# A change to a kernel

A Trainium2 kernel in raw Bass. Each change is traced through the code before it is run; then its result is given, and at the end why.

## The inputs

From the reference program:

~~~python
D_MODEL = 2048
BATCH = 1
SEQ = 512
DEPTH = 1
CHUNK = 64
HEAD_DIM = 64
EPS = 1e-5
A_Q_HEADS = 16
A_KV_HEADS = 4
A_GROUP = A_Q_HEADS // A_KV_HEADS
A_WINDOW = 128
A_PREV_CHUNKS = A_WINDOW // CHUNK - 1
A_WIDTH = A_Q_HEADS * HEAD_DIM
A_KV_WIDTH = A_KV_HEADS * HEAD_DIM
B_HEADS = 16
B_PREV_CHUNKS = 8
B_REL_CLIP = 256
B_WIDTH = B_HEADS * HEAD_DIM
IN_WIDTH = A_WIDTH + 2 * A_KV_WIDTH + 3 * B_WIDTH
D_FF = 4 * D_MODEL
NEG_INF = -1e30
kernel_name = "gated_chunk_hybrid_swa_relbias_encoder"
_drawn_inputs = setup_inputs
def setup_inputs(seed: int = 0) -> dict:
    key = jax.random.key(seed)
    ks = jax.random.split(key, 16)
    f32 = jnp.float32
    def w(k, shape, fan_in):
        return jax.random.normal(k, shape, f32) * (fan_in ** -0.5)
    return {
        "x": jax.random.normal(ks[0], (BATCH, SEQ, D_MODEL), f32),
        "norm_mix_g": 1.0 + 0.05 * jax.random.normal(ks[1], (DEPTH, D_MODEL), f32),
        "w_in": w(ks[2], (DEPTH, D_MODEL, IN_WIDTH), D_MODEL),
        "a_sinks": 0.5 * jax.random.normal(ks[3], (DEPTH, A_KV_HEADS, A_GROUP), f32),
        "b_rel_bias": 0.1 * jax.random.normal(ks[4], (DEPTH, B_HEADS, 2 * B_REL_CLIP + 1), f32),
        "w_branch_a": w(ks[5], (DEPTH, A_WIDTH, D_MODEL), A_WIDTH),
        "w_branch_b": w(ks[6], (DEPTH, B_WIDTH, D_MODEL), B_WIDTH),
        "w_gate": w(ks[7], (DEPTH, D_MODEL, 2 * D_MODEL), D_MODEL),
        "w_out": w(ks[8], (DEPTH, D_MODEL, D_MODEL), D_MODEL),
        "norm_mlp_g": 1.0 + 0.05 * jax.random.normal(ks[9], (DEPTH, D_MODEL), f32),
        "w_mlp_in": w(ks[10], (DEPTH, D_MODEL, D_FF), D_MODEL),
        "w_mlp_out": w(ks[11], (DEPTH, D_FF, D_MODEL), D_FF),
        "norm_final_g": 1.0 + 0.05 * jax.random.normal(ks[12], (D_MODEL,), f32),
    }
def setup_inputs(seed=0):
    import zlib
    import numpy as np
    out = dict(_drawn_inputs(seed))
    spreads = {}
    factors = {'norm_mix_g': 4.055, 'a_sinks': 52.776, 'b_rel_bias': 8.0, 'norm_mlp_g': 2.921}
    for name, (base, spread) in spreads.items():
        noise = np.random.default_rng([zlib.crc32(name.encode()), seed]).standard_normal(out[name].shape)
        drawn = base * np.exp(spread * noise) if base else spread * noise
        out[name] = __import__('jax').numpy.asarray(drawn.astype(out[name].dtype))
    for name, factor in factors.items():
        out[name] = (out[name] * factor).astype(out[name].dtype)
    return out
~~~

## The kernel

This version passes the check below. Parts that the changes do not touch are left out, as marked.

~~~python
from contextlib import ExitStack
import numpy as np
import concourse.bass as bass
from concourse import mybir
F32 = mybir.dt.float32
F32R = mybir.dt.float32r
ALU = mybir.AluOpType
ACT = mybir.ActivationFunctionType
AX = mybir.AxisListType
P = 128
D = 2048
SEQ = 512
CHUNK = 64
DH = 64
A_HEADS, A_KV, B_HEADS = 16, 4, 16
HEADS = A_HEADS + B_HEADS
A_WIDTH, A_KVW, B_WIDTH = A_HEADS * DH, A_KV * DH, B_HEADS * DH
REL = 256
D_FF = 4 * D
EPS = 1e-5
MASKED = -1e30
LOWEST = -3.0e38
KB = D // P
TT = SEQ // P
CB = 256
KU = 4
QC = 512
LAND, SPLIT = 4, 2
KP = KB // 2
FORMS = 7
SUBS = D_FF // CB
UP_UNITS = 4 * SUBS
IN_TURN = ((0, 0), (0, 1), (1, 0), (1, 1), (0, 2), (0, 3), (1, 2), (1, 3))
UP_ORDER = (list(IN_TURN) + [(s, v) for s in range(2, SUBS - 2) for v in range(4)]
            + [(SUBS - 2 + s, v) for s, v in IN_TURN])
UP_END = len(IN_TURN)
UP_FORM = (0, 3, 5, 1, 4, 2, 6)
CHUNKS = SUBS // 4
STEPS = 2 * CHUNKS
PIECES = 2 * FORMS
RING, RAW_SLOTS, FORM_SLOTS = 4, 12, 10
QUARTERS = (0, 2, 1, 3)
BLOCK_OF, SUM_OF = {0: 0, 3: 3, 5: 2}, {1: 0, 4: 1, 2: 2, 6: 3}
FORM_ORDER = (6, 1, 4, 0, 2, 3, 5)
FORMS_AT = {7: (6,), 8: (1,), 10: (4,), 11: (0,), 12: (2,), 13: (3, 5)}
# ... lines 46 to 52 stand in the diff
COL0 = {("q", "a"): 0, ("k", "a"): A_WIDTH, ("v", "a"): A_WIDTH + A_KVW,
        ("q", "b"): A_WIDTH + 2 * A_KVW, ("k", "b"): A_WIDTH + 2 * A_KVW + B_WIDTH,
        ("v", "b"): A_WIDTH + 2 * A_KVW + 2 * B_WIDTH}
UNITS1 = KU * len(BLOCKS)
SCORES_AT = [13 + 2 * k for k in range(16)] + [46, 48, 51, 53, 56, 59, 62, 65, 68, 71, 74, 76, 78, 81, 83, 85]
TURN_AT = [n + 1 for n in SCORES_AT]
PV_AT = [n + 2 for n in SCORES_AT]
PV_AT[28] = 81
def block_no(kind, mixer, index):
    return BLOCKS.index((kind, mixer, index))
def ready_count(c):
    return sum(kind != "g" for kind, _, _ in BLOCKS[:c + 1])
def slot_of(mixer, g):
    return 1 if mixer == "a" else g % 2
def up_place(s, v):
    return UP_ORDER.index((s, v))
def summed_in_dram(n):
    return n < UP_END or n >= UP_UNITS - UP_END
def up_landings(n):
    return 16 * sum(2 if summed_in_dram(k) else 1 for k in range(n % 3, n + 1, 3))
def form_places():
    now, spare, places = list(range(FORMS)), list(range(FORMS, FORM_SLOTS)), []
    for _ in range(CHUNKS):
        places.append(now)
        now, spare = [spare[0], now[0], now[1], spare[1], now[2], now[3], spare[2]], now[4:]
    return places
def form_count(c, f):
    return FORMS * c + (FORM_ORDER.index(f) if c else f) + 1
def head_tiles(h):
    if h < A_HEADS:
        places = ((4, 0), (4, P), (5, 0), (5, 2 * P))
        return [(max(0, t * P - CHUNK), P + CHUNK * (t > 0), *places[t], 2 * P * t - (P - CHUNK) * (t > 0))
                for t in range(TT)]
    out, at = [], 0
    for t in range(TT):
        n = (t + 1) * P
        out.append((0, n, *((4, 0), (4, P), (5, 0), (6, 0))[t], at))
        at += n
    return out
def turned_keys(h, t):
    return P * (1 + (t > 0)) if h < A_HEADS else P * (t + 1)
def bank_end(h, t):
    tiles = head_tiles(h)
    return max(i for i in range(TT) if tiles[i][2] == tiles[t][2]) + 1
PV_BANK = 7
PROBS = sum(n for _, n, _, _, _ in head_tiles(HEADS - 1))
def build(nc, x, w_in, a_sinks, b_rel_bias, w_branch_a, w_branch_b, w_gate, w_out,
          norm_final_g, x_features, norm_gains, identity_in, alibi_in, up_units, up_ends, down_blocks, out):
    rel_rows = nc.dram_tensor("rel_rows", (B_HEADS, REL_ROW), F32, kind="Internal").ap()
    hidden_rows = nc.dram_tensor("hidden_rows", (CHUNKS, 4, P, 4, CB), F32, kind="Internal").ap()
# ... lines 103 to 111 left out
    with ExitStack() as ctx:
# ... lines 113 to 193 left out
        token_block = sb("token_block", [P, 4, CB], F32, down_phase)
# ... lines 195 to 218 left out
        raw_form = [raw_forms[:, k, 0] for k in range(FORMS)] + [raw_form7[:, 0], raw_form8[:, 0], raw_form9[:, 0]]
        places = form_places()
# ... lines 221 to 246 left out
        def block_parts(c):
            kind, mixer, i = BLOCKS[c]
# ... lines 249 to 322 left out
        up_used = sem("up_used")
# ... lines 324 to 328 left out
        blocks_landed = [sem(f"blocks_landed{k}") for k in range(4)]
        block_summed = sem("block_summed")
# ... lines 331 to 337 left out
        piece_used = sem("piece_used")
# ... lines 339 to 349 left out
        N_BLOCKS1 = len(BLOCKS)
# ... lines 351 to 368 left out
        def _(sp):
# ... lines 370 to 392 left out
            for c, (kind, mixer, i) in enumerate(BLOCKS):
# ... lines 394 to 447 left out
            for n, (s, v) in enumerate(UP_ORDER):
                if n < 2:
                    sp.wait_ge(unit_lo, 4 * B4 - 2 + 2 * n)
                elif n == 2:
# ... lines 452 to 456 left out
                if summed_in_dram(n):
                    end = int(n >= UP_END)
                    if n in (0, UP_UNITS - UP_END):
                        sp.wait_ge(totals_added, 16 * 4 * (end + 1))
                    sums = up_totals[end, :, :, n - end * (UP_UNITS - UP_END), :]
                    sp.dma_start(up_raw[n % 3][:, 4:8, :], sums.rearrange("b p n -> p b n"))\
                        .then_inc(up_landed[n % 3], 16)
                if n >= 6 and UP_ORDER[n - 6][1] == 3 and UP_ORDER[n - 6][0] < SUBS - 2:
                    store_hidden(UP_ORDER[n - 6][0])
# ... lines 466 to 469 left out
            def load_hidden(c, b, dst):
                sp.dma_start(dst, hidden_rows[c, b]).then_inc(blocks_landed[b], 16)
            sp.wait_ge(up_used, UP_UNITS - 4)
            sp.wait_ge(hidden_stored, 16 * 4)
            load_hidden(0, 2, token_block[:])
            load_hidden(0, 3, raw_form[places[0][6]])
            load_hidden(0, 0, raw_form[places[0][0]])
            load_hidden(0, 1, raw_form[places[0][3]])
            sp.wait_ge(up_lo_done, UP_UNITS - 1)
# ... lines 479 to 481 left out
            sp.wait_ge(up_lo_done, UP_UNITS)
            load_raw(2)
            load_raw(3)
            sp.wait_ge(up_used, UP_UNITS)
            for i in range(4, 8):
                load_raw(i)
            store_hidden(SUBS - 2)
# ... lines 489 to 492 left out
            store_hidden(SUBS - 1)
            for i in range(RAW_SLOTS, PIECES * STEPS):
# ... lines 495 to 497 left out
                if m % 2 == 1 and m < STEPS - 1 and p == 2:
                    c = m // 2 + 1
                    sp.wait_ge(hidden_stored, 16 * (4 * c + 4) if c > 1 else 16 * SUBS)
                    sp.wait_ge(block_summed, 4 * c)
                    load_hidden(c, 2, token_block[:])
                    if c > 1:
                        sp.wait_ge(piece_used, PIECES * 2 * (c - 1))
                    load_hidden(c, 3, raw_form[places[c][6]])
                    load_hidden(c, 0, raw_form[places[c][0]])
                    load_hidden(c, 1, raw_form[places[c][3]])
# ... lines 508 to 514 left out
        def _(act):
# ... lines 516 to 520 left out
            def norm_block(i):
                if i == 0:
                    act.wait_ge(x_start_landed, 16)
                elif i == 2 or i % 4 == 0:
# ... lines 525 to 533 left out
            def evacuate(c):
                kind, mixer, i = BLOCKS[c]
# ... lines 536 to 544 left out
                elif mixer == "b" and i:
# ... lines 546 to 660 left out
                    split(b + 2, 3)
                split(i * PER2 + (B2 + PER2), 0)
                split(i * PER2 + (B2 + PER2), 1)
                gates(1, 1, i * 2 + 3)
            def merged_part(nb):
                act.wait_ge(merged, nb + 1)
                nc.scalar.activation(xn_hi[:, 2 * nb:2 * nb + 2, :], feat[:, 2 * nb:2 * nb + 2, :], ACT.Copy)\
                    .then_inc(merged_hi, 1)
            merged_part(0)
            split(B2_END, 2)
            merged_part(1)
            split(B2_END, 3)
            merged_part(2)
            for u in range(4):
                split(B2_END + 1, u)
                merged_part(3 + u)
            def form_high(kp):
                act.wait_ge(form_summed, 4 if kp < 4 else 8 if kp < 6 else 11)
                nc.scalar.activation(form_hi[kp], form_raw[kp][:, 0:FORMS, :], ACT.Copy).then_inc(form_hi_done, 1)
            for i in range(4):
                for u in range(8):
                    split(B3 + 2 * i + u // 4, u % 4)
                    if i == 0 and u == 1:
                        merged_part(NBR - 1)
                    if i == 3 and u >= 2 and u < 6:
                        form_high(u - 2)
            def up_high(n):
                if summed_in_dram(n):
                    act.wait_ge(up_landed[n % 3], up_landings(n))
                else:
                    act.wait_ge(up_summed, 3 * (n - UP_END) + 3)
                if n == 0:
                    act.wait_ge(unit_used, 4 * (B3 + 6) + 4)
                elif n == 1:
                    act.wait_ge(unit_used, 4 * B4)
                else:
                    act.wait_ge(up_used, n - 1)
                nc.scalar.activation(up_hi[n % 2], up_raw[n % 3][:, 1:8, :], ACT.Copy).then_inc(up_hi_done, 1)
            def first_product(s):
                act.wait_ge(up_used, up_place(s, 3) + 1)
                if s >= 2:
                    act.wait_ge(mixed, 5 * (s - 2) + 1)
                nc.scalar.activation(first_term[:, s % 2, :], up_products(s, 0, 1)[:, 0, :], ACT.Copy)\
                    .then_inc(first_copied, 1)
            def sum_squares(k):
                act.wait_ge(tile_added, 4 * TT)
                if k:
                    act.wait_ge(squared, SQUARED_X + k)
                t, q = k % TT, k // TT
# ... lines 710 to 722 stand in the diff
                    act.wait_ge(blocks_landed[(0, 1, 3)[f // 3]], 16 * (c + 1))
                else:
                    act.wait_ge(block_summed, 4 * c + {1: 1, 2: 2, 4: 3, 5: 4}[f])
                k = places[c][f]
                nc.scalar.activation(split_form[k][:, 1], raw_form[k], ACT.Copy).then_inc(split_form_hi, 1)
            def piece_high(i):
                act.wait_ge(down_landed[i % RAW_SLOTS], 16 * (i // RAW_SLOTS) + 16)
                if i == 0:
                    act.wait_ge(up_used, UP_UNITS - 1)
                elif i < RING:
                    act.wait_ge(up_used, UP_UNITS)
                else:
                    act.wait_ge(piece_used, i - RING + 1)
                nc.scalar.activation(ring[i % RING][:, 0, :], raw_of(i), ACT.Copy).then_inc(piece_hi, 1)
            def final_squares(q, t, k):
                if k >= 4:
                    act.wait_ge(squared, SQUARED_X + SQUARED_H + k - 3)
                nc.scalar.activation(unused_down[:, k % 4, :], x_tok[:, t, q * QC:(q + 1) * QC], ACT.Square,
# ... lines 741 to 752 stand in the diff
                if m == STEPS - 1 and p >= 3 and p < 7:
                    if p == 3:
                        act.wait_ge(evacuated, PIECES * (STEPS - 1))
                    for k in (2 * p - 6, 2 * p - 5):
                        final_squares((0, 2)[k // 4], k % 4, k)
                if m == STEPS - 1 and p == 12:
                    act.wait_ge(evacuated, PIECES * m + 8)
                    final_squares(1, 0, 8)
                    final_squares(1, 1, 9)
            ends = PIECES * (STEPS - 1)
            nc.scalar.activation(root_ahead[:], scale[:, 0, 0:1], ACT.Sqrt)
            act.wait_ge(evacuated, ends + 10)
            final_squares(3, 2, 10)
            final_squares(3, 3, 11)
            act.wait_ge(evacuated, ends + 11)
            final_squares(3, 0, 12)
            act.wait_ge(evacuated, ends + 12)
            final_squares(3, 1, 13)
            def final_scale(t0, group, left):
                roots(t0, t0 + 2, 2 + group)
                act.wait_ge(inverse_ready, 2 + group)
                act.wait_ge(gained, 3 + group)
                for t in (t0, t0 + 1):
                    part = x_tok[:, t, 0:D // 2] if left else x_tok[:, t, D // 2:D]
                    nc.scalar.activation(part, part, ACT.Copy, scale=stat[:, 5, t:t + 1]).then_inc(act_scaled, 1)
            final_scale(0, 0, True)
            act.wait_ge(evacuated, ends + 13)
            final_squares(1, 2, 14)
            act.wait_ge(evacuated, ends + 14)
            final_squares(1, 3, 15)
            final_scale(2, 1, False)
        @block.vector
        def _(dve):
            steps = [0]
            def step(ins):
                steps[0] += 1
                ins.then_inc(stat_step, 1)
                dve.wait_ge(stat_step, steps[0])
            def split(b, u):
                dve.wait_ge(unit_hi, 4 * b + (u + 1))
                s = u % SPLIT
                nc.vector.tensor_tensor(w_lo[:, s, :], landing[:, u % LAND, :], w_hi[:, s, :].bitcast(F32),
                                        ALU.subtract).then_inc(unit_lo, 1)
            def inverse_rms(t0, t1, squares_count, roots_count):
                dve.wait_ge(squared, squares_count)
                total, v, root, r, a, c = (stat[:, k, t0:t1] for k in range(6))
                step(nc.vector.tensor_reduce(total, squares[:, t0:t1, :], AX.X, ALU.add))
                nc.vector.tensor_scalar(v, total, 1.0 / D, EPS, ALU.mult, ALU.add).then_inc(var_ready, 1)
                dve.wait_ge(root_ready, roots_count)
# ... lines 802 to 813 left out
            def norm_block(i):
                dve.wait_ge(norm_hi, i + 1)
                nc.vector.scalar_tensor_tensor(out=xn_lo[:, i, :], in0=feat[:, i, :],
                                               scalar=gains[:, 0, i:i + 1], in1=xn_hi[:, i, :].bitcast(F32),
                                               op0=ALU.mult, op1=ALU.subtract).then_inc(norm_lo, 1)
            def by_token(blocks):
                return rms_row[:].unsqueeze(1).broadcast_to([P, blocks, SEQ])
            def scale_block(c):
                kind, mixer, i = BLOCKS[c]
# ... lines 823 to 831 left out
                elif kind == "k":
                    ins = nc.vector.tensor_tensor(scaled[:, 0:2, :], pair, by_token(2), ALU.mult)
                elif kind == "v":
# ... lines 835 to 838 left out
                elif mixer == "b":
# ... lines 840 to 849 left out
            def block_lo(c):
                if BLOCKS[c][0] == "g":
                    return
                dve.wait_ge(proj_hi, ready_count(c))
                kind, mixer, i = BLOCKS[c]
                if kind == "k":
                    for half in range(2):
                        r = half * DH
                        ins = nc.vector.tensor_tensor(k_half((mixer, i), 1, half), scaled[r:r + DH, 0:2, :],
                                                      k_half((mixer, i), 0, half).bitcast(F32), ALU.subtract)
# ... lines 860 to 862 left out
                nc.vector.tensor_tensor(lo, src, hi.bitcast(F32), ALU.subtract).then_inc(proj_ready, 1)
# ... lines 864 to 902 left out
            def turned_probs(h):
                for t, (first, n, bk, col, _) in enumerate(head_tiles(h)):
# ... lines 905 to 908 left out
                    nc.vector.tensor_tensor(turned_part(pt_lo, h, t), turned, turned_part(pt_hi, h, t).bitcast(F32),
                                            ALU.subtract)\
# ... lines 911 to 913 left out
            for i in range(KB):
                if i == 0:
                    dve.wait_ge(x_start_landed, 16)
                elif i == 2 or i % 4 == 0:
# ... lines 918 to 965 left out
            for g in range(KB // 2):
# ... lines 967 to 975 left out
                nc.vector.tensor_tensor(at_lo[:, 2 * g:2 * g + 2, :], feat[:, 2 * g:2 * g + 2, :],
                                        at_hi[:, 2 * g:2 * g + 2, :].bitcast(F32), ALU.subtract)\
# ... lines 978 to 1020 left out
            def merged_part(nb):
                dve.wait_ge(merged_hi, nb + 1)
                nc.vector.tensor_tensor(xn_lo[:, 2 * nb:2 * nb + 2, :], feat[:, 2 * nb:2 * nb + 2, :],
                                        xn_hi[:, 2 * nb:2 * nb + 2, :].bitcast(F32), ALU.subtract)\
# ... lines 1025 to 1057 left out
            def form_sums(k0, k1, before):
# ... lines 1059 to 1062 left out
                nc.vector.tensor_tensor(form(1), form(7), form(6), ALU.subtract).then_inc(form_summed, 1)
                nc.vector.scalar_tensor_tensor(out=form(2), in0=form(4), scalar=-1.0, in1=form(6), op0=ALU.mult,
                                               op1=ALU.subtract).then_inc(form_summed, 1)
                dve.wait_ge(form_summed, before + 2)
                nc.vector.tensor_tensor(form(5), form(3), form(2), ALU.add).then_inc(form_summed, 1)
            def form_low(kp):
                dve.wait_ge(form_hi_done, kp + 1)
                nc.vector.tensor_tensor(form_lo[kp], form_raw[kp][:, 0:FORMS, :], form_hi[kp].bitcast(F32),
                                        ALU.subtract).then_inc(form_lo_done, 1)
# ... lines 1072 to 1085 left out
                dve.wait_ge(up_landed[n % 3], up_landings(n))
                raw = up_raw[n % 3]
                nc.vector.tensor_tensor(raw[:, 4:6, :], raw[:, 1:4:2, :], raw[:, 0:1, :].broadcast_to([P, 2, CB]), ALU.add)\
                    .then_inc(up_summed, 1)
                before = 3 * (n - UP_END)
                dve.wait_ge(up_summed, before + 1)
                nc.vector.tensor_tensor(raw[:, 6, :], raw[:, 4, :], raw[:, 3, :], ALU.add).then_inc(up_summed, 1)
                dve.wait_ge(up_summed, before + 2)
                nc.vector.tensor_tensor(raw[:, 7, :], raw[:, 6, :], raw[:, 2, :], ALU.add).then_inc(up_summed, 1)
            def up_low(n):
                dve.wait_ge(up_hi_done, n + 1)
                nc.vector.tensor_tensor(up_lo[n % 2], up_raw[n % 3][:, 1:8, :], up_hi[n % 2].bitcast(F32),
                                        ALU.subtract).then_inc(up_lo_done, 1)
            def mixed_products(s):
                done = 5 * s
                dve.wait_ge(up_used, up_place(s, 3) + 1)
                dve.wait_ge(first_copied, s + 1)
                if s:
                    dve.wait_ge(hidden_ready, s)
                q1 = first_term[:, s % 2:s % 2 + 1, :].broadcast_to([P, 2, CB])
                fifth, seventh = up_products(s, 3, 4), up_products(s, 4, 5)
                nc.vector.tensor_tensor(mix[:, 0:5:4, :], up_products(s, 1, 6, 4), q1, ALU.add).then_inc(mixed, 1)
                dve.wait_ge(mixed, done + 1)
                nc.vector.tensor_tensor(mix[:, 5:6, :], fifth, mix[:, 4:5, :], ALU.subtract).then_inc(mixed, 1)
                nc.vector.tensor_tensor(mix[:, 6:7, :], seventh, mix[:, 4:5, :], ALU.add).then_inc(mixed, 1)
                dve.wait_ge(mixed, done + 3)
                nc.vector.tensor_tensor(mix[:, 1:3, :], up_products(s, 2, 7, 4), mix[:, 5:7, :], ALU.add)\
                    .then_inc(mixed, 1)
            def fourth_block(s):
                nc.vector.tensor_tensor(mix[:, 3:4, :], up_products(s, 3, 4), mix[:, 6:7, :], ALU.subtract)\
                    .then_inc(mixed, 1)
            def hidden(s):
                dve.wait_ge(mixed, 5 * s + 5)
                if s:
                    dve.wait_ge(hidden_stored, 16 * s)
                nc.vector.scalar_tensor_tensor(out=hidden_out[:], in0=mix[:, 0:4, :], scalar=0.0, in1=mix[:, 0:4, :],
                                               op0=ALU.max, op1=ALU.mult).then_inc(hidden_ready, 1)
            def token_scales():
                dve.wait_ge(squared, SQUARED_X + SQUARED_H)
                total, v, both, square = (stat[:, k, :] for k in (0, 1, 2, 4))
                first_rms = stat[:, 5, :]
                step(nc.vector.tensor_reduce(total, squares[:], AX.X, ALU.add))
                step(nc.vector.tensor_scalar(v, total, 1.0 / D, EPS, ALU.mult, ALU.add))
                step(nc.vector.tensor_tensor(square, first_rms, first_rms, ALU.mult))
                step(nc.vector.tensor_tensor(both, square, v, ALU.mult))
                step(nc.vector.reciprocal(scale[:, 0, :], both))
                nc.vector.tensor_scalar(scale[:, 1, :], scale[:, 0, :], -1.0, None, ALU.mult).then_inc(scale_ready, 1)
            up_low(0)
            residual(3)
# ... lines 1135 to 1141 stand in the diff
                    form_sums(2, 4, 8)
# ... lines 1143 to 1149 stand in the diff
                    hidden(UP_ORDER[n - 3][0])
                if n == 28:
                    token_scales()
                if not summed_in_dram(min(n + 2, UP_UNITS - 1)):
                    up_sums(n + 2)
            def form_split_lo(c, f):
                dve.wait_ge(split_form_hi, form_count(c, f))
                dve.wait_ge(block_summed, 4 * c + (3, 2, 4, 4, 3, 4, 1)[f])
                k = places[c][f]
                nc.vector.tensor_tensor(split_form[k][:, 0], raw_form[k], split_form[k][:, 1].bitcast(F32),
                                        ALU.subtract).then_inc(split_form_lo, 1)
            def piece_low(i):
                dve.wait_ge(piece_hi, i + 1)
                part = ring[i % RING]
                nc.vector.tensor_tensor(part[:, 1, :], raw_of(i), part[:, 0, :].bitcast(F32), ALU.subtract)\
                    .then_inc(piece_lo, 1)
            def add_product(m, j):
                n = m % 2
                dve.wait_ge(piece_used, PIECES * m + 2 * j + 2)
                if m == 0 and j == 1:
                    dve.wait_ge(tile_added, 4 * TT)
                    dve.wait_ge(scale_ready, 1)
                if j in (4, 5):
                    dve.wait_ge(evacuated, PIECES * m + 2 * (j - 3) + 2)
                elif m >= 2:
                    dve.wait_ge(evacuated, PIECES * (m - 1))
                if m >= STEPS - 2 and j == 1:
                    dve.wait_ge(corrected, 6 * (m - STEPS + 3))
                for t in range(2):
                    src = bank[:, down_bank(m, j) + t, :]
                    if j == 0 and m < 2:
                        ins = nc.vector.tensor_copy(first_sum[:, n, t, :], src)
                    elif j == 0:
                        ins = nc.vector.tensor_tensor(first_sum[:, n, t, :], first_sum[:, n, t, :], src, ALU.add)
                    else:
                        row, half, minus = ADDED[j]
                        dst = x_tok[:, 2 * row + t, half * D // 2 + n * QC:half * D // 2 + (n + 1) * QC]
                        ins = nc.vector.scalar_tensor_tensor(
                            out=dst, in0=src, scalar=scale[:, minus, 2 * row + t:2 * row + t + 1], in1=dst,
                            op0=ALU.mult, op1=ALU.add)
                    ins.then_inc(evacuated, 1)
            def add_first_sum(m):
                n = m % 2
                dve.wait_ge(evacuated, PIECES * m + 2)
                for row, half, minus in ((0, 1, 1), (1, 0, 0), (1, 1, 1)):
                    for t in range(2):
                        dst = x_tok[:, 2 * row + t, half * D // 2 + n * QC:half * D // 2 + (n + 1) * QC]
                        nc.vector.scalar_tensor_tensor(
                            out=dst, in0=first_sum[:, n, t, :], scalar=scale[:, minus, 2 * row + t:2 * row + t + 1],
                            in1=dst, op0=ALU.mult, op1=ALU.add).then_inc(corrected, 1)
            def times_gain(q, t0, t1, count):
                dve.wait_ge(squared, SQUARED_X + SQUARED_H + count)
                h = x_tok[:, t0:t1, q * QC:(q + 1) * QC]
                gain = gain_row[:, q * QC:(q + 1) * QC].unsqueeze(1).broadcast_to([P, t1 - t0, QC])
# ... lines 1204 to 1219 stand in the diff
                    add_product(g // FORMS, g % FORMS)
                    if g % FORMS == 0 and g // FORMS >= STEPS - 2:
                        add_first_sum(g // FORMS)
                if m % 2 == 1 and m < STEPS - 1:
                    for f in FORMS_AT.get(p, ()):
                        form_split_lo(m // 2 + 1, f)
                if m == STEPS - 1 and p == 7:
                    dve.wait_ge(gain3_landed, 16)
                    times_gain(0, 0, TT, 4)
                if m == STEPS - 1 and p == 9:
                    times_gain(2, 0, TT, 8)
            def final_scale(t, done, last):
                c = stat[:, 5, t:t + 1]
                whole, end = x_tok[:, t, done * QC:(done + 1) * QC], x_tok[:, t, last * QC:(last + 1) * QC]
                nc.vector.tensor_scalar(whole, whole, c, None, ALU.mult)
                nc.vector.scalar_tensor_tensor(out=end, in0=end, scalar=c, in1=gain_row[:, last * QC:(last + 1) * QC],
                                               op0=ALU.mult, op1=ALU.mult).then_inc(dve_scaled, 1)
            times_gain(1, 0, 2, 10)
            add_product(STEPS - 1, 5)
            times_gain(3, 2, 4, 12)
            inverse_rms(0, 2, SQUARED_X + SQUARED_H + 14, 2)
            dve.wait_ge(gained, 2)
            final_scale(0, 2, 3)
            add_product(STEPS - 1, 6)
            final_scale(1, 2, 3)
            inverse_rms(2, 4, SQUARED_X + SQUARED_H + 16, 3)
            dve.wait_ge(evacuated, PIECES * STEPS)
            final_scale(2, 0, 1)
            final_scale(3, 0, 1)
        @block.gpsimd
        def _(pool):
            def add(out, a, b):
                return nc.gpsimd.tensor_tensor(out, a, b, ALU.add)
            def subtract(out, a, b):
                return nc.gpsimd.tensor_tensor(out, a, b, ALU.subtract)
            def form_sums():
                pool.wait_ge(block_raw, 8)
                def form(f):
                    return form_raw_a[:, :, f, :]
                subtract(form(1), form(7), form(6)).then_inc(form_summed, 1)
                subtract(form(4), form(0), form(7)).then_inc(form_summed, 1)
                pool.wait_ge(form_summed, 1)
                subtract(form(2), form(1), form(0)).then_inc(form_summed, 1)
                pool.wait_ge(form_summed, 3)
                add(form(5), form(3), form(2)).then_inc(form_summed, 1)
                pool.wait_ge(block_raw, 12)
                subtract(form_raw_b[:, :, 4, :], form_raw_b[:, :, 0, :], form_raw_b[:, :, 7, :]).then_inc(form_summed, 1)
            def totals(m, part):
                if m < 2:
                    blocks, sums = up_ends[m], up_totals[m]
                else:
                    step = m - 2
                    blocks, sums = down_blocks[step // 2, step % 2], down_totals[step // 2, step % 2]
                def copied(src, dst):
                    pool.dma_start(dst, src).then_inc(totals_copied, 16)
                def added(src, dst):
                    pool.dma_start(dst, src, accum_op=ALU.add, max_dma_last_dim=8192).then_inc(totals_added, 16)
                if part == 0:
                    copied(blocks[0], sums[0])
                    copied(blocks[1], sums[1])
                elif part == 1:
                    pool.wait_ge(totals_copied, 16 * (4 * m + 2))
                    added(blocks[1], sums[0])
                    added(blocks[2], sums[1])
                elif part == 2:
                    pool.wait_ge(totals_added, 16 * (4 * m + 2))
                    copied(sums[0], sums[2])
                elif part == 3:
                    pool.wait_ge(totals_copied, 16 * (4 * m + 3))
                    added(blocks[2], sums[2])
                elif part == 4:
                    pool.wait_ge(totals_added, 16 * (4 * m + 3))
                    copied(sums[2], sums[3])
                else:
                    pool.wait_ge(totals_copied, 16 * (4 * m + 4))
                    added(blocks[3], sums[3])
            for m in range(2 + STEPS):
                pool.wait_ge(unit_used, 12 + 8 * m if m < 10 else 84 + 10 * (m - 9))
                for part in range(6):
                    totals(m, part)
            form_sums()
            def block_sum(c, f):
                k = places[c]
                if f == 1:
                    pool.wait_ge(blocks_landed[2], 16 * c + 16)
                    pool.wait_ge(blocks_landed[3], 16 * c + 16)
                    ins = subtract(raw_form[k[1]], token_block[:], raw_form[k[6]])
                elif f == 2:
                    pool.wait_ge(blocks_landed[0], 16 * c + 16)
                    pool.wait_ge(block_summed, 4 * c + 1)
                    ins = subtract(raw_form[k[2]], raw_form[k[1]], raw_form[k[0]])
                elif f == 4:
                    ins = subtract(raw_form[k[4]], raw_form[k[0]], token_block[:])
                else:
                    pool.wait_ge(blocks_landed[1], 16 * c + 16)
                    pool.wait_ge(block_summed, 4 * c + 2)
                    ins = add(raw_form[k[5]], raw_form[k[3]], raw_form[k[2]])
                ins.then_inc(block_summed, 1)
            def next_sum(m, f, products):
# ... lines 1319 to 1326 stand in the diff
        @block.tensor
        def _(pe):
            def product(dst, a_hi, a_lo, b_hi, b_lo, start, stop, **kw):
                nc.tensor.matmul(dst, a_hi, b_hi, start=start, stop=False, **kw)
                nc.tensor.matmul(dst, a_hi, b_lo, start=False, stop=False, **kw)
                return nc.tensor.matmul(dst, a_lo, b_hi, start=False, stop=stop, **kw)
            def turn(i, k):
                for t in range(TT):
                    ins = nc.tensor.transpose(bank[:, quad_of(i) + k, t * P:(t + 1) * P],
                                              x_tok[:, t, QUARTERS[i] * QC + k * P:QUARTERS[i] * QC + (k + 1) * P],
                                              identity[:])
                ins.then_inc(turned, 1)
            def spread_rms():
                pe.wait_ge(ones_ready, 1)
                pe.wait_ge(diagonal_ready, 1)
                nc.tensor.matmul(bank[:, SPREAD_BANK, :], ones, rms_diagonal.rearrange("p t n -> p (t n)"),
                                 start=True, stop=True).then_inc(row_made, 1)
            def first_block():
                for u in range(KU):
                    pe.wait_ge(unit_lo, u + 1)
                    s = u % SPLIT
                    wh = w_hi[:, s, :].rearrange("p (k n) -> p k n", n=CB)
                    wl = w_lo[:, s, :].rearrange("p (k n) -> p k n", n=CB)
                    for k in range(KU):
                        i = KU * u + k
                        pe.wait_ge(norm_lo, i + 1)
                        for nb in range(2):
                            cols = slice(nb * P, (nb + 1) * P)
                            ins = product(bank[:, nb, :], wh[:, k, cols], wl[:, k, cols], xn_hi[:, i, :],
                                          xn_lo[:, i, :], i == 0, i == KB - 1)
                    ins.then_inc(unit_used, 1)
            def features(b, u, pair, k0, first, last, x_hi, x_lo):
                pe.wait_ge(unit_lo, 4 * b + (u + 1))
                s = u % SPLIT
                wh = w_hi[:, s, :].rearrange("p (k n) -> p k n", n=CB)
                wl = w_lo[:, s, :].rearrange("p (k n) -> p k n", n=CB)
                for nb in range(2):
                    for k in range(KU):
                        cols = slice(nb * P, (nb + 1) * P)
                        ins = product(bank[:, pair + nb, :], wh[:, k, cols], wl[:, k, cols],
                                      x_hi[:, k0 + k, :], x_lo[:, k0 + k, :],
                                      first and k == 0, last and k == KU - 1)
                ins.then_inc(unit_used, 1)
            def values(b, u, pair):
                pe.wait_ge(unit_lo, 4 * b + (u + 1))
                s = u % SPLIT
                wh = w_hi[:, s, :].rearrange("p (k n) -> p k n", n=CB)
                wl = w_lo[:, s, :].rearrange("p (k n) -> p k n", n=CB)
                for k in range(KU):
                    for t in range(TT):
# ... lines 1377 to 1435 left out
            for n in range(KU, UNITS1):
                c, u = n // KU, n % KU
                kind, _, _ = BLOCKS[c]
# ... lines 1439 to 1479 left out
            def quarter(i):
                for u in range(8):
# ... lines 1482 to 1485 left out
                    for k in range(2):
                        kb = 2 * u + k
                        for t in range(TT):
                            if kb == 0 and t == 0 and i < 2:
                                pe.wait_ge(att_ready if i == 0 else branch_b, HEADS if i == 0 else NBR)
                            elif kb == 0 and i >= 2:
# ... lines 1492 to 1506 left out
            def up(n, s, v):
# ... lines 1508 to 1510 left out
                elif v == 0:
# ... lines 1512 to 1522 left out
                ins.then_inc(up_used, 1)
            for n, (s, v) in enumerate(UP_ORDER):
# ... lines 1525 to 1527 left out
            def banks_free(m, j):
                if m == 0 and j < 2:
                    pe.wait_ge(mixed, 5 * (SUBS - 1 + j))
                elif m == 1 and j == 0:
                    pe.wait_ge(mixed, 5 * SUBS)
                elif j == 0:
                    pe.wait_ge(evacuated, PIECES * (m - 2) + 8)
                elif j == 1:
                    pe.wait_ge(evacuated, PIECES * (m - 1) + 12)
                elif j == 2 and m:
                    pe.wait_ge(evacuated, PIECES * m)
                elif j > 2:
                    pe.wait_ge(evacuated, PIECES * m + {3: 2, 4: 6, 5: 4, 6: 10}[j])
            for i in range(PIECES * STEPS):
# ... lines 1542 to 1547 left out
                part, form = ring[i % RING], split_form[places[m // 2][j]]
# ... lines 1549 to 1556 left out
                ins.then_inc(piece_used, 1)
# ... lines 1558 to 1571 left out
def kernel(**inputs):
# ... lines 1573 to 1578 left out
    w_up = inputs["w_mlp_in"].reshape(2, 4, 2, P, SUBS, 2, P)
    up_units = np.stack([w_up[k, ..., n, :].transpose(3, 0, 2, 1, 4) for k, n in ((0, 1), (0, 0), (1, 0), (1, 1))],
                        axis=3).reshape(SUBS, 4, P, 4 * CB)
    up_ends = np.stack([np.stack([up_units[s, v].reshape(P, 4, CB)[:, (1, 0, 3, 2)] for s, v in part], axis=2)
                        .transpose(1, 0, 2, 3) for part in (UP_ORDER[:UP_END], UP_ORDER[-UP_END:])])
# ... lines 1584 to 1596 left out
~~~

## The check

Each version is built for the chip and then run in the instruction-level simulator with its race detector on. The run must end, and the outputs must be finite and agree with the reference within bounds. A version can fail by a data race, a semaphore race, a deadlock, NaN or inf, wrong values, a read of memory that it has not written, or a refusal by the build. The simulator fills memory that was never written with NaN and refuses most reads of bytes that still belong to an earlier tile.

## Change 1, to the kernel above

~~~diff
--- before.py
+++ after.py
@@ -46,7 +46,7 @@
 ADDED = (None, (1, 1, 0), (0, 1, 1), (0, 0, 0), (1, 1, 1), (0, 1, 0), (1, 0, 0))
 STRIP = 512
 REL_ROW = 640
-BLOCKS = ([("k", "a", 0), ("v", "a", 0), ("q", "a", 0), ("q", "a", 1), ("k", "b", 0), ("q", "a", 2),
+BLOCKS = ([("k", "a", 0), ("q", "a", 0), ("v", "a", 0), ("q", "a", 1), ("k", "b", 0), ("q", "a", 2),
            ("v", "b", 0), ("q", "a", 3), ("g", "a", 0), ("g", "b", 0), ("q", "b", 0)]
           + [(kind, "b", g) for g in (1, 2, 3) for kind in "qkv"]
           + [("g", "a", 1), ("g", "b", 1)])
@@ -710,13 +710,15 @@
                 nc.scalar.activation(unused_squares[:], x_tok[:, t, q * QC:(q + 1) * QC], ACT.Square,
                                      accum_out=squares[:, t, q:q + 1]).then_inc(squared, 1)
             for n in range(UP_UNITS):
+                if n == UP_UNITS - 1:
+                    first_product(SUBS - 2)
                 up_high(n)
                 if n in (3, 4):
                     for kp in (2 * n - 2, 2 * n - 1):
                         form_high(kp)
                 if n >= 8 and n < 8 + SQUARED_H:
                     sum_squares(n - 8)
-                if n >= 2 and UP_ORDER[n - 2][1] == 3:
+                if n >= 2 and UP_ORDER[n - 2][1] == 3 and n < UP_UNITS - 1:
                     first_product(UP_ORDER[n - 2][0])
             def form_split_hi(c, f):
                 if f in (0, 3, 6):
@@ -741,12 +743,16 @@
                                      accum_out=squares[:, t, q:q + 1]).then_inc(squared, 1)
             for i in range(PIECES * STEPS):
                 m, p = i // PIECES, i % PIECES
-                if m == 0 and p % 2 == 0:
+                if i == 0:
+                    form_split_hi(0, 0)
+                    form_split_hi(0, 1)
+                elif m == 0 and p >= 6 and p % 2 == 0:
                     form_split_hi(0, p // 2)
+                piece_high(i)
                 if i == 1:
-                    act.wait_ge(up_used, UP_UNITS)
                     first_product(SUBS - 1)
-                piece_high(i)
+                elif i == 3:
+                    form_split_hi(0, 2)
                 if m % 2 == 1 and m < STEPS - 1:
                     for f in FORMS_AT.get(p, ()):
                         form_split_hi(m // 2 + 1, f)
@@ -1135,7 +1141,23 @@
             up_low(1)
             for k in range(12, 16):
                 form_block(k)
+            def first_block_sum(f):
+                k = places[0]
+                if f == 1:
+                    dve.wait_ge(blocks_landed[2], 16)
+                    dve.wait_ge(blocks_landed[3], 16)
+                    a, b = token_block[:], raw_form[k[6]]
+                elif f == 2:
+                    dve.wait_ge(blocks_landed[0], 16)
+                    dve.wait_ge(block_summed, 1)
+                    a, b = raw_form[k[1]], raw_form[k[0]]
+                else:
+                    a, b = raw_form[k[0]], token_block[:]
+                nc.vector.tensor_tensor(raw_form[k[f]], a, b, ALU.subtract).then_inc(block_summed, 1)
             for n in range(2, UP_UNITS):
+                if n == UP_UNITS - 1:
+                    first_block_sum(1)
+                    mixed_products(SUBS - 2)
                 up_low(n)
                 if n == 2:
                     form_sums(0, 2, 5)
@@ -1143,7 +1165,7 @@
                 if n in (3, 4):
                     for kp in (2 * n - 2, 2 * n - 1):
                         form_low(kp)
-                if UP_ORDER[n - 2][1] == 3:
+                if UP_ORDER[n - 2][1] == 3 and n < UP_UNITS - 1:
                     mixed_products(UP_ORDER[n - 2][0])
                 if n > 2 and UP_ORDER[n - 3][1] == 3:
                     fourth_block(UP_ORDER[n - 3][0])
@@ -1204,16 +1226,23 @@
                 nc.vector.tensor_tensor(h, h, gain, ALU.mult).then_inc(gained, 1)
             for i in range(PIECES * STEPS):
                 m, p = i // PIECES, i % PIECES
-                if m == 0 and p % 2 == 0:
-                    if p == 2:
-                        mixed_products(SUBS - 1)
-                        fourth_block(SUBS - 1)
+                if i == 0:
+                    fourth_block(SUBS - 2)
+                    first_block_sum(2)
+                    first_block_sum(4)
+                    form_split_lo(0, 0)
+                elif i == 1:
+                    hidden(SUBS - 2)
+                    form_split_lo(0, 1)
+                elif m == 0 and p >= 6 and p % 2 == 0:
                     form_split_lo(0, p // 2)
                 piece_low(i)
-                if i == 0:
-                    fourth_block(SUBS - 2)
-                    hidden(SUBS - 2)
-                if i == 5:
+                if i == 1:
+                    mixed_products(SUBS - 1)
+                    fourth_block(SUBS - 1)
+                elif i == 3:
+                    form_split_lo(0, 2)
+                elif i == 6:
                     hidden(SUBS - 1)
                 if i % 2 == 0 and i >= 4:
                     g = i // 2 - 2
@@ -1319,8 +1348,9 @@
                 if m % 2 == 1 and m < STEPS - 1:
                     pool.wait_ge(piece_used, PIECES * m + 2 * products)
                     block_sum(m // 2 + 1, f)
-            for f in (1, 2, 4, 5):
-                block_sum(0, f)
+            pool.wait_ge(block_summed, 3)
+            pool.wait_ge(piece_used, 3)
+            block_sum(0, 5)
             for m in range(STEPS):
                 for products, f in enumerate((1, 2, 4, 5)):
                     next_sum(m, f, products + 1)
~~~

### Trace

1. Hunks in the diff's order.
 - `BLOCKS`: `("v","a",0)` and `("q","a",0)` trade indices 1 and 2. This touches the per-block counts of the projection phase that are looked up by name for these two blocks.
 - ACT up loop: `first_product(SUBS - 2)` moves ahead of `up_high(127)`, and n = 127 is excluded from the old place.
 - ACT down loop: form splits 0 and 1 at i = 0, form 2 after piece 3, and `first_product(SUBS - 1)` after `piece_high(1)`. An explicit `up_used` wait goes.
 - DVE: new `first_block_sum`. Sum 1 and `mixed_products(30)` come before `up_low(127)`.
 - DVE down loop: fourth/hidden/mixed and the low splits are re-placed.
 - Pool: for chunk 0 only `block_sum(0, 5)` remains, behind `block_summed >= 3` and `piece_used >= 3`.

2. Constants. `SUBS` = 8192/256 = 32 and `UP_UNITS` = 128. `UP_ORDER[120:]` is (30,0),(30,1),(31,0),(31,1),(30,2),(30,3),(31,2),(31,3). So (30,3) sits at 125 and (31,3) at 127. `PIECES` = 14, and `places[0]` = 0..6.

3. The `BLOCKS` swap. Does a consumer meet its block too early? Scores start at unit 13, turns at 14, PV at 15. Block 1 ends with unit 7 and block 2 with unit 11, so q arrives earlier than before, and v ends at unit 11, ahead of 15. `ready_count` counts every kind but "g", so the counts at indices 1 and 2 stay 2 and 3. `block_no` looks up by name and `COL0` is keyed by name, so columns follow the block. q needs `rms_row`, which block 0 (k) already uses through `by_token(2)`. Bank choice and evacuation are in left-out lines (1377 to 1479, 536 to 544). No printed line hard-codes index 1 or 2. This remains the part least visible.

4. ACT at n = 127. `first_product(30)` waits `up_used >= 126` and `mixed >= 141`. `up_used` 126 needs units through 125, whose high and low parts were issued earlier on both engines. `mixed` 141 belongs to s = 28. `up_high(127)` itself waits `up_used >= 126`, so no new dependence arises. At n = 126 the test looks at (30,2) and at n = 125 at (31,1), so s = 30 is done exactly once.

5. DVE at n = 127. `first_block_sum(1)` waits `blocks_landed[2]` and `[3]` at 16. SP issues those loads after `up_used >= 124` and `hidden_stored >= 64`, both reachable without `up_low(127)`. `mixed_products(30)` then waits `first_copied >= 31` (step 4) and `hidden_ready >= 30`. `hidden(29)` runs at n = 122, because (29,3) is at 119. No cycle.

6. Could writing `raw_form[1]` this early hit a live up-phase buffer? The old Pool code wrote slot 1 behind the same landings, which imply only `up_used >= 124`, and slots 2 and 4 had no stronger wait. DVE writing them later in its own program order is no looser.

7. The high plane of form 1. ACT now writes `split_form[1][:, 1]` at i = 0, with `up_used` known only to 126, where formerly the 128 wait came first. Does it overlap something unit 126 or 127 still reads? The declaration is left out. `raw_forms[:, k, 0]` has a plane index after k, and the low split's wait table (3,2,4,4,3,4,1) is exactly the last sum reading each raw form. That fits the low plane lying on the raw bytes and the high plane lying between raw k and raw k+1. Those neighbours were already written from `up_used` 124 on, and `split_form[0][:, 1]` was written at i = 0 before. An overlap is unlikely, though not excluded by a printed line.

8. In-place hazards. Sum 2 reads raw 1 and raw 0; sum 4 reads raw 0 and `token_block`. `form_split_lo(0,0)` waits `block_summed >= 3`, so both are complete. `form_split_lo(0,1)` waits 2. Form 2's low waits 4, after Pool's sum 5 has read raw 2. Sum 2 reads raw 1 behind `block_summed >= 1`, so DVE's own read-after-write has the semaphore the Trainium skill (VectorE page) demands. Sum 4 has no landing wait, but DVE already waited for landings 0, 2 and 3.

9. Is `block_summed`, now incremented by two engines, ambiguous? DVE makes 1, 2, 3 in order. Pool increments only after `>= 3`, making 4. DVE makes none afterwards. ACT's waits 1, 2, 3, 4 each have one meaning, and SP's `block_summed >= 4` before reloading `token_block` covers DVE's readers.

10. Pool's `piece_used >= 3` against DVE's form 2 at i = 3. Piece 2 uses form 1 and needs `piece_low(2)`, the form 1 low split from i = 1, and `mixed >= 160` from `banks_free(0, 1)`. The latter comes from `mixed_products(31)` and `fourth_block(31)` after `piece_low(1)`. All precede i = 3 on DVE, so PE reaches 3, Pool adds, and DVE passes. Piece 4 then gets form 2.

11. `mixed_products(31)` waits `up_used >= 128`, `first_copied >= 32` and `hidden_ready >= 31`. ACT's `first_product(31)` follows `piece_high(1)` and waits `up_place(31, 3) + 1` = 128, which replaces the removed wait. `hidden(30)` ran earlier at i = 1, behind `mixed >= 155` from `fourth_block(30)` at i = 0. `fourth_block(30)` reads `mix[6]`, complete by the earlier wait for `done + 3`. PE's piece 0 waits `mixed >= 155`, met at DVE's i = 0.

12. `hidden(31)` at i = 6 waits `hidden_stored >= 496`. SP issues `store_hidden(30)` after `load_raw(7)`, before any load from 12 on. Pieces through 6 are among those issued ahead, so no cycle. `add_product(0,1)` at i = 6 needs `piece_used >= 4`, which PE reaches from pieces prepared already.

13. Split order. ACT does forms 0, 1 (i = 0), 2 (i = 3), 3 to 6 (i = 6, 8, 10, 12). DVE does 0 (i = 0), 1 (i = 1), 2 (i = 3), then 3 to 6. `form_count(0, f)` = f + 1 matches both. Form 5's high waits 4 at i = 10, after Pool.

14. Legality. The new DVE sums are fp32 SBUF `tensor_tensor` subtracts over whole tiles, with the operands Pool used; subtraction order is the same for f = 1, 2 and 4.

15. Forecast. No cycle, ambiguous count or unordered access follows from the printed lines. The riskiest new access is ACT's early write of form 1's high plane, made acceptable by neighbours already written from `up_used` 124 on. Next is the `BLOCKS` swap, carried by name lookup and unchanged counts. The version should pass.

Verdict before the run: it passes the check (chance of passing: 76 in 100).

### Result

The version passed the check. It also gave the right result on a Trainium2 chip.

## Why change 1 passed

A near version deadlocked:

~~~text
DeadlockException: Deadlock detected!
simulate(): machine quiescent with 8 timeline(s) still parked — deadlock:
  Core 0: PL waits for DVE, DVE waits for PL.
  The program has branches, so an instruction said to be still to come may never run.
  Core 0: PL is stuck at I-8675 (EventSemaphore, just before kernel.py:1280): block_summed (Sem190) is 1 and must be >= 2. DVE I-7284 (TensorTensor, kernel.py:1154) would add 1, but comes 5 instructions after I-7276, where DVE is stuck; 30 more instructions would add to it.
[cut]
~~~

From that version to this one:

~~~diff
--- before.py
+++ after.py
@@ -1148,8 +1148,10 @@
                     dve.wait_ge(blocks_landed[3], 16)
                     a, b = token_block[:], raw_form[k[6]]
-                else:
+                elif f == 2:
                     dve.wait_ge(blocks_landed[0], 16)
                     dve.wait_ge(block_summed, 1)
                     a, b = raw_form[k[1]], raw_form[k[0]]
+                else:
+                    a, b = raw_form[k[0]], token_block[:]
                 nc.vector.tensor_tensor(raw_form[k[f]], a, b, ALU.subtract).then_inc(block_summed, 1)
             for n in range(2, UP_UNITS):
@@ -1227,9 +1229,10 @@
                 if i == 0:
                     fourth_block(SUBS - 2)
-                    hidden(SUBS - 2)
+                    first_block_sum(2)
+                    first_block_sum(4)
                     form_split_lo(0, 0)
                 elif i == 1:
+                    hidden(SUBS - 2)
                     form_split_lo(0, 1)
-                    first_block_sum(2)
                 elif m == 0 and p >= 6 and p % 2 == 0:
                     form_split_lo(0, p // 2)
@@ -1346,7 +1349,6 @@
                     pool.wait_ge(piece_used, PIECES * m + 2 * products)
                     block_sum(m // 2 + 1, f)
-            pool.wait_ge(block_summed, 2)
+            pool.wait_ge(block_summed, 3)
             pool.wait_ge(piece_used, 3)
-            block_sum(0, 4)
             block_sum(0, 5)
             for m in range(STEPS):
~~~

The place that could most easily have broken is the DVE queue at i = 0. `form_split_lo(0, 0)` overwrites nothing until `dve.wait_ge(block_summed, 4 * c + (3, 2, 4, 4, 3, 4, 1)[f])` is met, which for f = 0 means 3. DVE itself must therefore have issued enough sums by then. Here `first_block_sum(1)` has added 1 before `up_low(127)`, and `first_block_sum(2)` and `first_block_sum(4)` stand directly in front of that split, giving 3. Pool's `pool.wait_ge(block_summed, 3)` then opens, and `block_sum(0, 5)` makes the fourth.

The near version put the split first, ran `first_block_sum(2)` only at i = 1, and left sum 4 to Pool behind `pool.wait_ge(block_summed, 2)`. Its message shows exactly that: `block_summed (Sem190) is 1 and must be >= 2`, Pool waiting for a DVE instruction that stands behind DVE's own stuck one. The message does not name DVE's wait; likely it is `form_split_lo(0, 0)` waiting for 3, since that split precedes sum 2 there.

The rule, read from the code and confirmed by the message, is that an in-order queue cannot pass a wait whose increment stands later on that queue, or on another engine that needs that later increment.

The trace in hindsight. Step 8 decided it: the wait for 3 comes after sums 2 and 4 on DVE; steps 9 and 10 close Pool's side. Step 7 is false in a detail: the table is "exactly the last sum reading each raw form". That holds for forms 0, 1, 2, 3 and 6; for forms 4 and 5 the counts 3 and 4 are those of the sums that write them, which no sum reads. Steps 3 and 7 rested on left-out lines (bank choice and evacuation after the `BLOCKS` swap; the buffer declarations). The simulator pass settles both doubts for the checker, and the chip run gave the right result.

To carry over. When sums that feed a counting semaphore move from one engine's queue to another, compare each wait on that queue with the increments already issued ahead of it, and check that any missing ones come from an engine not itself waiting for a later increment there.
